# A change to a kernel

A Trainium2 kernel in Tile. Each change is traced through the code before it is run; then its result is given, and at the end why.

## The inputs

From the reference program:

~~~python
D_MODEL = 1024
BATCH = 1
SEQ = 4096
DEPTH = 1
ATTN_HEADS = 8
ATTN_KV_HEADS = 2
ATTN_HEAD_DIM = 64
Q_PER_KV = ATTN_HEADS // ATTN_KV_HEADS
WINDOW = 128
ATTN_BLOCK = WINDOW
ATTN_WIDTH = ATTN_HEADS * ATTN_HEAD_DIM
KV_WIDTH = ATTN_KV_HEADS * ATTN_HEAD_DIM
HGRN_HEADS = 4
HGRN_KEY_DIM = 128
HGRN_VAL_DIM = 128
HGRN_WIDTH = HGRN_HEADS * HGRN_VAL_DIM
HGRN_KEY_WIDTH = HGRN_HEADS * HGRN_KEY_DIM
HGRN_CHUNK = 32
MIX_WIDTH = ATTN_WIDTH + HGRN_WIDTH
IN_SPLITS = [ATTN_WIDTH, KV_WIDTH, KV_WIDTH, HGRN_KEY_WIDTH, HGRN_KEY_WIDTH, HGRN_WIDTH, HGRN_WIDTH]
IN_WIDTH = sum(IN_SPLITS)
N_GROUPS = 4
EXPERTS_PER_GROUP = 8
N_EXPERTS = N_GROUPS * EXPERTS_PER_GROUP
TOP_K = 2
EXPERT_FF = D_MODEL // 4
NORM_EPS = 1e-6
NEG_INF = -1e30
kernel_name = "hymba_swa_sink_hgrn2_hmoe_layer"
_drawn_inputs = setup_inputs
def setup_inputs(seed: int = 0) -> dict:
    key = jax.random.key(seed)
    ks = jax.random.split(key, 24)
    f32 = jnp.float32
    L, D = DEPTH, D_MODEL
    def nrm(k, shape, scale):
        return jax.random.normal(k, shape, f32) * scale
    return {
        "x": nrm(ks[0], (BATCH, SEQ, D), 1.0),
        "c": nrm(ks[1], (BATCH, D), 1.0),
        "ln1_pre": 1.0 + nrm(ks[2], (L, D), 0.02),
        "ln1_post": 1.0 + nrm(ks[3], (L, D), 0.02),
        "ln2_pre": 1.0 + nrm(ks[4], (L, D), 0.02),
        "ln2_post": 1.0 + nrm(ks[5], (L, D), 0.02),
        "w_ada": nrm(ks[6], (L, D, 6 * D), 0.25 * D ** -0.5),
        "b_ada": nrm(ks[7], (L, 6 * D), 0.01),
        "w_in": nrm(ks[8], (L, D, IN_WIDTH), D ** -0.5),
        "attn_sinks": nrm(ks[9], (L, ATTN_HEADS), 0.5),
        "attn_out_norm": 1.0 + nrm(ks[10], (L, ATTN_WIDTH), 0.02),
        "hgrn_lb": nrm(ks[11], (L + 1, HGRN_KEY_WIDTH), 0.1),
        "hgrn_out_norm": 1.0 + nrm(ks[12], (L, HGRN_WIDTH), 0.02),
        "w_out": nrm(ks[13], (L, MIX_WIDTH, D), MIX_WIDTH ** -0.5),
        "w_router_group": nrm(ks[14], (L, D, N_GROUPS), D ** -0.5),
        "b_router_group": nrm(ks[15], (L, N_GROUPS), 0.01),
        "w_router_expert": nrm(ks[16], (L, D, N_EXPERTS), D ** -0.5),
        "b_router_expert": nrm(ks[17], (L, N_EXPERTS), 0.01),
        "w_exp_gate": nrm(ks[18], (L, N_EXPERTS, D, EXPERT_FF), D ** -0.5),
        "w_exp_up": nrm(ks[19], (L, N_EXPERTS, D, EXPERT_FF), D ** -0.5),
        "w_exp_down": nrm(ks[20], (L, N_EXPERTS, EXPERT_FF, D), EXPERT_FF ** -0.5),
    }
def setup_inputs(seed=0):
    import zlib
    import numpy as np
    out = dict(_drawn_inputs(seed))
    spreads = {}
    factors = {'ln1_pre': 4.386,
     'ln1_post': 5.681,
     'ln2_post': 29.891,
     'attn_sinks': 26.608,
     'attn_out_norm': 5.927,
     'hgrn_lb': 8.0,
     'hgrn_out_norm': 7.603,
     'b_router_group': 8.0,
     'b_router_expert': 5.51}
    for name, (base, spread) in spreads.items():
        noise = np.random.default_rng([zlib.crc32(name.encode()), seed]).standard_normal(out[name].shape)
        drawn = base * np.exp(spread * noise) if base else spread * noise
        out[name] = __import__('jax').numpy.asarray(drawn.astype(out[name].dtype))
    for name, factor in factors.items():
        out[name] = (out[name] * factor).astype(out[name].dtype)
    return out
~~~

## The kernel

This version passes the check below. Parts that the changes do not touch are left out, as marked.

~~~python
import math
from contextlib import ExitStack
import concourse.bass as bass
import concourse.tile as tile
from concourse import mybir
from concourse.masks import make_identity
from concourse._compat import with_exitstack
F32 = mybir.dt.float32
F16 = mybir.dt.float16
FR = mybir.dt.float32r
BF = mybir.dt.bfloat16
I32 = mybir.dt.int32
# ... lines 13 to 17 left out
PSUM = bass.MemoryType.PSUM
DRAM = bass.MemoryType.DRAM
P = 128
D = 1024
# ... lines 22 to 24 left out
class Clock:
    DMA = 360.0
    LAG = {"PE": 110.0, "Activation": 150.0, "DVE": 127.0, "Pool": 100.0, "dma": 150.0}
    def __init__(self):
        self.at, self.wr, self.use, self.slot, self.count, self.last, self.tags = {}, {}, {}, {}, {}, {}, {}
# ... lines 30 to 54 left out
    def place(self, t):
# ... lines 56 to 60 left out
        self.last[slot] = t.name
        self.wr[t.name] = []
    def note(self, ins):
        eng, op = str(ins.engine).split(".")[-1], str(ins.opcode)
        rd = [s for s in map(self.span, ins.ins) if s]
# ... lines 66 to 133 left out
WAIT = "wait"
# ... lines 135 to 137 left out
    def add(self, line, first=False):
        self.live.insert(0 if first else len(self.live), [line, self.clock.at.get("PE", 0.0), False, ()])
# ... lines 140 to 158 left out
    def run(self, line=None):
# ... lines 160 to 174 left out
class Ring:
# ... lines 176 to 186 left out
    def take(self):
        return (yield from take([self]))[1]
    def drop(self, *tiles):
        self.gone.update(t.tensor.name for t in tiles)
def take(rings):
    while True:
        R = next((R for R in rings if R.free()), None)
        if R is None:
            yield WAIT
            continue
        yield [R.next()[1]]
        if R.free():
            pool, name, bufs = R.next()
            t = pool.tile(R.shape, R.dt, name=name, bufs=bufs)
            R.out.append(t.tensor.name)
            R.clock.place(t.tensor)
            return R, t
# ... lines 204 to 207 left out
    def tile(self, shape, dt):
        n = 1
        for d in shape[1:]:
            n *= d
        words = -(-n * SIZE.get(dt, 4) // 4)
        self.used += words
        t = self.flat[:shape[0], self.used - words:self.used].bitcast(dt)
        dims = "abcd"[:len(shape) - 1]
        return t.rearrange("p (%s) -> p %s" % (" ".join(dims), " ".join(dims)), **dict(zip(dims[1:], shape[2:])))
class Layer:
    def __init__(self, tc, a, T):
        self.caps = self.CAPS
        self.clock = Clock()
        self.tc, self.nc, self.a, self.T = tc, self.clock.wrap(tc.nc), a, T
# ... lines 222 to 229 left out
    def no_dep(self, ins, kind, reason):
        for j in self.issued.get(kind, []):
            self.tc.declare_no_dep(ins.ins, j.ins, reason=reason)
    def copy(self, dst, src, scale=None):
        at, n = self.clock.at, src.free_size()
        if at.get("Activation", 0.0) + n / 1.2 + 50 <= at.get("DVE", 0.0) + n / 0.96 + 66:
            return self.nc.scalar.activation(dst, src, AF.Copy, scale=1.0 if scale is None else scale)
        if scale is None:
            return self.nc.vector.tensor_copy(dst, src)
        return self.nc.vector.tensor_scalar_mul(dst, src, scale)
    def mul(self, dst, a, b, late):
        at, n = self.clock.at, dst.free_size()
        late = late or at.get("Pool", 0.0) + 2.15 * n > at.get("DVE", 0.0) + n / 0.96 + 1500
        (self.nc.vector if late else self.nc.gpsimd).tensor_tensor(dst, a, b, op=ALU.mult)
    def scatter(self, dst, idx, src, kind, reason, **kw):
        self.nc.gpsimd.memset(self.spacer, 0.0)
        i = self.nc.gpsimd.indirect_dma_start(
            out=dst, out_offset=bass.IndirectOffsetOnAxis(ap=idx, axis=0), in_=src, in_offset=None, **kw)
        self.no_dep(i, kind, reason)
        self.issued.setdefault(kind, []).append(i)
        return i
    def gather(self, dst, src, idx, **kw):
        return self.nc.gpsimd.indirect_dma_start(
            out=dst, out_offset=None, in_=src, in_offset=bass.IndirectOffsetOnAxis(ap=idx, axis=0), **kw)
    def rstd(self, pool, ss, n, width, name, bufs=None, also=None):
        nc, m = self.nc, ss.shape[0]
        v = pool.tile([P, n], F32, name=name + "v", bufs=bufs)[:m]
        if also is None:
# ... lines 258 to 263 left out
    def setup(self, ctx):
        tc, nc = self.tc, self.nc
        self.dram = ctx.enter_context(tc.tile_pool(name="dram", bufs=1, space=DRAM))
        NT, T = self.NT, self.T
        d = self.dram
        self.hg_d = [d.tile([P, 512], F32, name=f"hg_d{i}") for i in range(NT)]
# ... lines 270 to 278 stand in the diff
        self.ident = cst.tile([P, P], F32, name="ident")
        make_identity(nc, self.ident)
        self.mhalf = cst.tile([P, 4], F32, name="mhalf")
        nc.vector.memset(self.mhalf, -0.5)
        self.cum = cst.tile([P, 36], BF, name="cum")
        self.eord = cst.tile([P, 32], I32, name="eord")
        self.place = cst.tile([P, 2, 32], F32, name="place")
        self.pm = cst.tile([32, 32], F32, name="pm")
        self.cap = cst.tile([P, 32], BF, name="cap")
        self.trows = cst.tile([P, 1], I32, name="trows")
        self.spacer = cst.tile([1, 1], F32, name="spacer")
    def pools(self, ctx):
# ... lines 291 to 294 left out
        cst = ctx.enter_context(tc.tile_pool(name="b_c", bufs=1))
# ... lines 296 to 300 left out
        self.nc.scalar.activation(dst_hi, src, AF.Copy, scale=scale)
        self.nc.vector.scalar_tensor_tensor(dst_lo, src, scale, dst_hi, op0=ALU.mult, op1=ALU.subtract)
    def pow2floor(self, t):
        ti = t.bitcast(I32)
        self.nc.vector.tensor_scalar(ti, ti, 0x7F800000, None, op0=ALU.bitwise_and)
    def start(self, ip, w16h, load_x, h_sum, h_norm, h_flip, h_split, consts):
        nc, a, it, sw, isw, bA, bB, bnd = self.nc, self.a, self.it, self.sw, self.isw, self.bA, self.bB, self.bnd
        ps_j, ps_t, ps_s, ps_o = self.ps
        H, NW = 256, 4
# ... lines 310 to 312 left out
        nc.scalar.dma_start(bt[:, 0], a["b_ada"][0, 0:D].rearrange("(k p) -> p k", p=P))
        nc.scalar.dma_start(bt[:, 1], a["b_ada"][0, D:2 * D].rearrange("(k p) -> p k", p=P))
        nc.scalar.dma_start(bt[:, 2], a["ln1_pre"][0].rearrange("(k p) -> p k", p=P))
        wav = a["w_ada"][0].rearrange("(p k) n -> p k n", k=KC)
        order = "aawawxawawawawaww"
        was, wss, done, rows = [], [], {"a": 0, "w": 0}, []
        queue = list(order)
# ... lines 320 to 335 left out
                    wss.append(ip.tile([P, 2048], F32, name="ws", bufs=NW))
# ... lines 337 to 354 left out
        def ada(c):
            if c % 2 == 0:
                rows.append((ps_s, ps_j)[c // 4].tile([1, 2, H], F32, name=("ps_s", "ps_j")[c // 4]))
# ... lines 358 to 449 left out
    def g_side(self, mp, pool, w16a):
# ... lines 451 to 454 left out
        H = 256
# ... lines 456 to 538 left out
    def out_scales(self, mp, load, loaded, no):
# ... lines 540 to 557 left out
        rows = am[:, :KC * n].rearrange("p (k i) -> p k i", i=n)
# ... lines 559 to 587 left out
    def sweep1(self, w16a):
        tc, nc, a, T = self.tc, self.nc, self.a, self.T
        NB = 2 * P
        NBLK = T // NB
        with ExitStack() as ctx:
            ent = ctx.enter_context
            cst = ent(tc.tile_pool(name="m_cst", bufs=1))
# ... lines 595 to 644 left out
            def h_sum(b):
# ... lines 646 to 648 left out
                for t in range(2):
                    junk = (hT[:, 2 * t:2 * t + 2].rearrange("p k u n -> p (k u n)") if b else
# ... lines 651 to 655 left out
            def h_flip(b, kk):
                pt = st["pt", b, kk] = ps_t.tile([P, 2, NB], F32, name="ps_t")
# ... lines 658 to 667 left out
                    nc.vector.tensor_scalar(hf[:, k2], st["pt", b, kk][:, k2], bA[:, k:k + 1], bB[:, k:k + 1],
                                            op0=ALU.mult, op1=ALU.add)
# ... lines 670 to 838 left out
                    Sn = hg.tile([P, 4, P], F32, name="S", bufs=2)
# ... lines 840 to 867 left out
            with tc.tile_pool(name="i_p", bufs=1) as ip:
# ... lines 869 to 873 left out
            S0 = hg.tile([P, 4, P], F32, name="S", bufs=2)
# ... lines 875 to 963 left out
    def g_wo(self):
# ... lines 965 to 976 left out
        for k in range(KC):
            ws = staged[k]
# ... lines 979 to 985 left out
    def sweep2(self, w16a):
        tc, nc, a, T, NT = self.tc, self.nc, self.a, self.T, self.NT
        NB = 2 * P
        NBLK = T // NB
        RB = 4
        batch = [RB * i for i in range(NT // RB)] + [NT - 2, NT]
        c16, st = self.c16, self.st2
        with ExitStack() as ctx:
            ent = ctx.enter_context
            cst = ent(tc.tile_pool(name="n_cst", bufs=1, reuse_waits="tile"))
# ... lines 996 to 1006 left out
            down, idi = const([P, 8], F32, "down"), const([P, NT], I32, "idi")
# ... lines 1008 to 1016 left out
            for i, t in ((1, A2), (2, B2), (0, G1)):
                nc.sync.dma_start(t, self.mod_d[i].to_broadcast([P, D]))
            nc.sync.dma_start(br[:, 0:4], self.bcast(a["b_router_group"], 4))
            nc.sync.dma_start(br[:, 4:36], self.bcast(a["b_router_expert"], 32))
            def g_const():
                jp = op.tile([P, P], I32, name="xr")
# ... lines 1023 to 1027 left out
                nc.gpsimd.iota(down, pattern=[[-1, 8]], base=8, channel_multiplier=0,
# ... lines 1029 to 1052 left out
                nc.scalar.activation(wr16[:, :, 0], wr, AF.Copy, scale=rs[:, 6:7])
                yield
                nc.vector.scalar_tensor_tensor(wr16[:, :, 1], wr, rs[:, 6:7], wr16[:, :, 0],
                                               op0=ALU.mult, op1=ALU.subtract)
# ... lines 1057 to 1067 stand in the diff
                for r in range(32):
                    nc.gpsimd.memset(self.cap[:, r:r + 1], float(self.caps[r]))
                st["fill"] = True
            def g_attn(n):
# ... lines 1072 to 1075 left out
                mix = op.tile([P, D], F32, name="mix")
# ... lines 1077 to 1128 left out
                def tr(g, kb):
# ... lines 1130 to 1132 left out
                    pt = ps_t.tile([P, 4, P], F32, name="ps_t")
# ... lines 1134 to 1174 left out
                for kk in (1, 0):
# ... lines 1176 to 1180 left out
                    pt = ps_t.tile([P, 4, P], F32, name="ps_t")
# ... lines 1182 to 1208 left out
            def g_post(n):
# ... lines 1210 to 1227 left out
                if late:
                    junk = op.tile([P, D], F32, name="mix")
                else:
                    hT = at.tile([P, 2, KC, P], F16, name="h2T", bufs=2)
                    junk = hT[:, 0].rearrange("p k n -> p (k n)")
# ... lines 1233 to 1245 left out
                def half(kk):
                    yield [h2, "ps_t"]
                    pt = ps_t.tile([P, 4, P], F32, name="ps_t")
# ... lines 1249 to 1254 left out
                if late:
                    other = half(1)
# ... lines 1257 to 1283 left out
                pl = ps_s.tile([P, 2, 36], F32, name="ps_s")
# ... lines 1285 to 1293 left out
            def g_route(m):
# ... lines 1295 to 1297 left out
                n0, B = batch[m], batch[m + 1] - batch[m]
                def tile(shape, dt, name, bufs=1):
                    return st["end", m].tile(shape, dt) if end else rt.tile(shape, dt, name=name, bufs=bufs)
# ... lines 1301 to 1304 left out
                def first(dst, s, v, vmax, n, fi):
# ... lines 1306 to 1319 left out
                gm = tile([P, 6, RB], F32, "gm")[:, :, :B]
                sf = tile([P, 3, RB], F32, "sf")[:, :, :B]
# ... lines 1322 to 1326 left out
                g1 = tile([P, RB, 4], F32, "g1")[:, :B]
                yield from first(g1, sf[:, 2], l4, gm[:, 0], 4, fi)
                nc.scalar.activation(ge, ge, AF.Exp)
                yield
                et = big[:, 0, :B].rearrange("p b (e g) -> p b e g", g=4)
                nc.vector.tensor_tensor(et, lg[:, :, 4:36].rearrange("p b (g e) -> p b e g", g=4),
                                        g1[:, :, None, :].to_broadcast([P, B, 8, 4]), op=ALU.mult)
                yield
                nc.vector.tensor_reduce(es, et, axis=AX.X, op=ALU.add)
                nc.vector.tensor_reduce(gm[:, 1], ge, axis=AX.X, op=ALU.add)
                for c in range(2):
                    yield
                    nc.vector.tensor_reduce(gm[:, 2 + c], es, axis=AX.X, op=ALU.max)
                    if c == 0:
                        nc.vector.reciprocal(gm[:, 1], gm[:, 1])
                    yield
                    yield from first(o8[:, c], sf[:, c], es, gm[:, 2 + c], 8, fi)
# ... lines 1344 to 1347 left out
                oh = (st["lgs", m].rearrange("p b e -> p (b e)").bitcast(BF)[:, :64 * RB]
                      .rearrange("p (c b e) -> p c b e", c=2, e=32)[:, :, :B])
                for c in range(2):
                    nc.vector.tensor_tensor(oh[:, c].rearrange("p b (g e) -> p b g e", g=4),
                                            g1.rearrange("p b (g o) -> p b g o", o=1).to_broadcast([P, B, 4, 8]),
                                            o8[:, c][:, :, None, :].to_broadcast([P, B, 4, 8]), op=ALU.mult)
                mm = tile([P, RB, 36], BF, "mm")[:, :B]
# ... lines 1355 to 1360 left out
                pr = ps_s.tile([P, RB, 36], F32, name="ps_s")[:, :B]
                nc.tensor.matmul(pr, before, mm, start=True, stop=False)
                nc.tensor.matmul(pr, ones, cum[:, None, :].to_broadcast([P, B, 36]), start=False, stop=B == 1)
                for j in range(B - 1):
# ... lines 1365 to 1371 stand in the diff
                    nc.vector.tensor_reduce(cs, mm.rearrange("p b e -> p e b"), axis=AX.X, op=ALU.add)
                nc.scalar.activation(gm[:, 3], gm[:, 3], AF.Exp)
                for c in range(2):
                    nc.vector.scalar_tensor_tensor(sf[:, c], sf[:, 2], 8.0, sf[:, c], op0=ALU.mult, op1=ALU.add)
                nc.vector.tensor_scalar(sf[:, 2], sf[:, 2], -float(T), float(4 * T), op0=ALU.mult, op1=ALU.add)
                nc.vector.tensor_scalar(sf[:, 0:2], sf[:, 0:2], -float(T), float(40 * T), op0=ALU.mult, op1=ALU.add)
                ev = big[:, :, :B]
# ... lines 1379 to 1383 left out
                for c in range(2):
                    nc.vector.tensor_reduce(gm[:, 4 * c], ev[:, c], axis=AX.X, op=ALU.add)
                nc.vector.tensor_reduce(gm[:, 5], g1, axis=AX.X, op=ALU.add)
                yield
# ... lines 1388 to 1393 stand in the diff
                nc.vector.tensor_scalar_add(gm[:, 4], gm[:, 3], 1.0)
                yield
                nc.vector.reciprocal(gm[:, 4], gm[:, 4])
                yield
                nc.vector.tensor_mul(pl[:, :, 0, 2], gm[:, 1], gm[:, 4])
                yield
                nc.vector.tensor_mul(pl[:, :, 1, 2], pl[:, :, 0, 2], gm[:, 3])
                nc.vector.tensor_add(cum, cum, cs)
                if m == max(0, NT // RB - 2):
# ... lines 1403 to 1406 left out
                for b in range(B):
                    for c in range(2):
                        self.scatter(self.tab_d, sl[:, c, b:b + 1], pl[:, b, c], "tab", "other rows of the table")
                        yield rest
                    self.scatter(self.list_d, sl[:, 2, b:b + 1], idi[:, n0 + b:n0 + b + 1], "list",
                                 "other rows of the list")
# ... lines 1413 to 1417 left out
            def g_order():
# ... lines 1419 to 1422 left out
                ei, ef = cut(32, 2, I32), cut(32, 2)
# ... lines 1424 to 1429 left out
                pi, pj, pt = cut(P, 1, I32), cut(P, 1), cut(P, 1)
# ... lines 1431 to 1442 left out
                same, gl = cut(32, 32), cut(32, 4)
# ... lines 1444 to 1505 left out
            w = rt.tile([P, 2, RB, 32], F32, name="big").rearrange("p c b e -> p (c b e)")[:32, :P]
            nc.vector.tensor_copy(w, counts().to_broadcast([32, P]))
            pv = ps_s.tile([P, 32], F32, name="ps_s")
            nc.tensor.matmul(pv, w, self.pm, start=True, stop=True)
            nc.vector.tensor_copy(self.place[:, 1], pv)
    CAPS = (384,384,384, 368, 352, 352, 320, 272, 384, 352, 336, 304, 304, 288, 256, 256,
            352, 304, 304, 288, 272, 256, 256, 256, 320, 288, 256, 256, 256, 256, 256, 256)
    def order(self, cp, rp, rps):
        nc, T, NT = self.nc, self.T, self.NT
        cnt = self.place[:, 1]
        one = rp.tile([P, 32], F32, name="one")
        nc.vector.memset(one, 1.0)
        ov = rp.tile([P, 32], F32, name="ov")
        nc.vector.tensor_sub(ov, cnt, self.cap)
        nc.vector.tensor_scalar(ov, ov, 0.0, 127.0, op0=ALU.max, op1=ALU.add)
        oi = rp.tile([P, 32], I32, name="oi")
# ... lines 1522 to 1524 left out
        oc = self.oc = rp.tile([P, 33], F32, name="oc")
        nc.vector.memset(oc[:, 0:1], 0.0)
        nc.vector.tensor_tensor_scan(oc[:, 1:33], one, ov, 0.0, ALU.mult, ALU.add)
        self.nover = cp.tile([P, 1], I32, name="nover")
        nc.vector.tensor_copy(self.nover, oc[:, 32:33])
        gsz = rp.tile([P, 4], F32, name="gsz")
        nc.vector.tensor_reduce(gsz, cnt.rearrange("p (g e) -> p g e", e=8), axis=AX.X, op=ALU.add)
        gbase = self.gbase = cp.tile([P, 5], F32, name="gbase")
# ... lines 1533 to 1543 stand in the diff
        yield
        self.yrow = cp.tile([P, P], I32, name="yrow")
        nc.vector.tensor_tensor(self.yrow.rearrange("p (g n) -> p g n", g=4),
                                pt[:, 1].rearrange("p (g n) -> p g n", g=4),
                                gbase[:, 0:4].rearrange("p (g o) -> p g o", o=1).to_broadcast([P, 4, 32]),
# ... lines 1549 to 1556 stand in the diff
        nc.gpsimd.iota(pi, pattern=[[0, 1]], base=0, channel_multiplier=1)
        pidx = rp.tile([P, 1], F32, name="pidx")
        nc.vector.tensor_copy(pidx, pi)
        gt = rp.tile([P, 33], F32, name="gt")
        nc.vector.tensor_scalar(gt, oc, pidx, None, op0=ALU.is_gt)
        oh = rp.tile([P, 32], F32, name="oh")
        nc.vector.tensor_sub(oh, gt[:, 1:33], gt[:, 0:32])
        st = rp.tile([P, 32], F32, name="st")
        nc.vector.tensor_scalar(st, oc[:, 0:32], pidx, -128.0, op0=ALU.subtract, op1=ALU.mult)
        nc.vector.tensor_add(st, st, self.cap)
        nc.vector.scalar_tensor_tensor(st, eid, float(T), st, op0=ALU.mult, op1=ALU.add)
        o2 = rp.tile([P, 3, 32], F32, name="o2")
        nc.vector.tensor_mul(o2[:, 0], oh, eid)
        nc.vector.tensor_mul(o2[:, 1], oh, st)
        nc.vector.tensor_tensor(o2[:, 2].rearrange("p (g e) -> p g e", g=4),
                                oh.rearrange("p (g e) -> p g e", g=4),
                                self.gbase[:, 0:4].rearrange("p (g o) -> p g o", o=1).to_broadcast([P, 4, 8]),
                                op=ALU.mult)
        o2s = rp.tile([P, 3], F32, name="o2s")
# ... lines 1576 to 1578 left out
    def list_rows(self, cp, rp):
        nc, T, NT = self.nc, self.T, self.NT
        gbase = self.gbase
        q = rp.tile([P, NT], F32, name="q")
# ... lines 1583 to 1585 left out
        gid = rp.tile([P, 4], F32, name="gid")
        gi = rp.tile([P, 4], I32, name="gi")
        nc.vector.tensor_scalar(gi, self.eord.rearrange("p (g e) -> p g e", e=8)[:, :, 0], 3, None,
                                op0=ALU.logical_shift_right)
        yield
        nc.vector.tensor_copy(gid, gi)
# ... lines 1592 to 1607 stand in the diff
        yield
        row = rp.tile([P, NT], F32, name="row")
        nc.vector.tensor_scalar(row, q, gid[:, 0:1], None, op0=ALU.add)
        step = rp.tile([P, 3], F32, name="step")
        nc.vector.tensor_sub(step, gid[:, 1:4], gid[:, 0:3])
        for i in range(3):
            t = rp.tile([P, NT], F32, name="tq")
            nc.vector.tensor_scalar(t, q, gbase[:, i + 1:i + 2], step[:, i:i + 1], op0=ALU.is_ge, op1=ALU.mult)
# ... lines 1616 to 1618 left out
        self.lrow = cp.tile([P, NT], I32, name="lrow")
        nc.vector.tensor_copy(self.lrow, row)
    def experts(self):
        tc, nc, a, T, NT = self.tc, self.nc, self.a, self.T, self.NT
        caps = self.caps
        CM = max(P, *caps)
        wv = [a[k][0].rearrange("e (p k) f -> (e p) (k f)", p=P) for k in ("w_exp_gate", "w_exp_up")]
        wv.append(a["w_exp_down"][0].rearrange("e (p k) f -> (e p) (k f)", p=P))
        with ExitStack() as ctx:
            ent = ctx.enter_context
            ws_p = ent(tc.tile_pool(name="e_ws", bufs=1, reuse_waits="tile"))
            cp = ent(tc.tile_pool(name="e_c", bufs=1, reuse_waits="tile"))
            wp = ent(tc.tile_pool(name="e_w", bufs=1, reuse_waits="tile"))
            xg_p = ent(tc.tile_pool(name="e_xg", bufs=1, reuse_waits="tile"))
            xT_p = ent(tc.tile_pool(name="e_xT", bufs=1, reuse_waits="tile"))
            ap_ = ent(tc.tile_pool(name="e_a", bufs=2, reuse_waits="tile"))
            yp = ent(tc.tile_pool(name="e_y", bufs=1, reuse_waits="tile"))
            fp = ent(tc.tile_pool(name="e_f", bufs=1, reuse_waits="tile"))
            ps_g = ent(tc.tile_pool(name="ps_g", bufs=4, space=PSUM, reuse_waits="tile"))
            ps_x = ent(tc.tile_pool(name="ps_x", bufs=2, space=PSUM, reuse_waits="tile"))
            ps_d = ent(tc.tile_pool(name="ps_d", bufs=2, space=PSUM, reuse_waits="tile"))
            WS = Ring(self.clock, ws_p, [P, 2048], F32, "ws", 3, [(fp, "ws3", 1)])
            W = Ring(self.clock, wp, [P, 2048], FR, "w", 8)
            XG = Ring(self.clock, xg_p, [P, D], F32, "xg", 4)
            YY = Ring(self.clock, fp, [P, 2 * D], F32, "yy", 2)
            XT = Ring(self.clock, xT_p, [P, 2, CM], FR, "xT", 13)
            Y = Ring(self.clock, yp, [P, D], F32, "y", 3)
# ... lines 1646 to 1662 left out
            def x_chunk(xc, xg, k, C):
                yield ["ps_x"]
                px = ps_x.tile([P, CM], F32, name="ps_x")
# ... lines 1666 to 1670 left out
            def gate_up(xT, w, C, r=None, end=(), last=False):
                ps = []
                for i in range(2):
                    pg = ps_g.tile([P, CM], F32, name="ps_g")[:, :C]
                    for k in range(KC):
                        if r is not None and i == 0:
# ... lines 1677 to 1683 left out
                        if last and i:
                            XT.drop(xT[k])
                        yield 0
                    W.drop(*end[i:i + 1])
                    ps.append(pg)
                    if i == 0:
                        th = self.th = ap_.tile([P, CM], F32, name="th")[:, :C]
# ... lines 1691 to 1697 stand in the diff
                    for f in range(2):
                        yield [avs[f]]
                        for n, (u, v) in enumerate(((0, 0), (1, 0), (0, 1))):
                            nc.tensor.matmul(pd, avs[f][:, u, j * P:j * P + m], wd[f][:, v, c * 512:(c + 1) * 512],
                                             start=(f == 0 and n == 0), stop=(f == 1 and n == 2))
# ... lines 1703 to 1713 stand in the diff
                self.scatter(a["out"][0], rows, y, "out", "rows of other tokens", compute_op=ALU.add,
                             bounds_check=T - 1, oob_is_err=False)
            def run(g):
                while True:
# ... lines 1718 to 1721 left out
            def load_w(r, i, e):
                t = yield from WS.take()
                nc.sync.dma_start(t, wv[i].rearrange("(e p) n -> e p n", p=P)[bass.ds(e, 1)]
                                  .rearrange("e p n -> (e p) n"))
                st["ws", r, i] = t
            tile_n = [-(-c // P) for c in caps]
            def load_x(r, j, x):
                m = min(P, caps[r] - j * P)
                self.gather(x[:m], self.h2_d, self.tokid[:m, 4 * r + j:4 * r + j + 1])
# ... lines 1731 to 1739 left out
            rp = ent(tc.tile_pool(name="r_p", bufs=1, reuse_waits="tile"))
            steps = self.order(cp, rp, ps_x)
            next(steps)
            n_over = nc.values_load(self.nover[0:1, 0:1], min_val=0, max_val=P)
            with tc.For_i(0, n_over, 1) as it:
                pidx = self.over(rp)
                of = fp.tile([P, 3], F32, name="of")
                nc.sync.dma_start(of, self.over_d[bass.ds(it, 1), :].to_broadcast([P, 3]))
                oi = fp.tile([P, 4], I32, name="oi")
# ... lines 1749 to 1755 stand in the diff
                x = run(XG.take())
                self.gather(x, self.h2_d, oi[:, 3:4])
                xT, avs = [], []
                wl = [run(W.take()) for _ in range(4)]
                ws = [run(YY.take()) for i in range(2)]
                for i in range(2):
                    self.gather(ws[i], wv[i], oi[:, 0:1])
                for k in range(KC):
                    xT.append(run(XT.take()))
                    run(x_chunk(xT[k], [x], k, P))
                def split(t, i, f):
                    v, part = pieces(t, ws[i % 2], i, f)
# ... lines 1768 to 1771 left out
                for f in range(2):
                    run(gate_up(xT, [split(wl[2 * f + i], i, f) for i in range(2)], P))
                    avs.append(act(*self.gu, P))
                self.gather(ws[0], wv[2], oi[:, 0:1])
                y = run(Y.take())
                run(down(avs, [split(wl[f], 2, f) for f in range(2)], 0, P, y, pf[:, 2:3]))
                nc.gpsimd.indirect_dma_start(
                    out=self.y_d, out_offset=bass.IndirectOffsetOnAxis(ap=oi[:, 2:3], axis=0), in_=y,
                    in_offset=None, bounds_check=2 * T - 1, oob_is_err=False)
                for ring in (W, XG, XT, Y, YY):
# ... lines 1782 to 1784 left out
            for j in range(tile_n[0]):
                load_x(0, j, run(XG.take()))
            run(steps)
            eord = cp.tile([P, 32], I32, name="eord")
            nc.gpsimd.tensor_copy(eord, self.eord)
            G2 = cp.tile([P, D], F32, name="G2")
            nc.scalar.dma_start(G2, self.mod_d[3].to_broadcast([P, D]))
# ... lines 1792 to 1802 left out
            def g_hi():
                for r, i, f in places:
                    while ("ws", r, i) not in st:
                        yield WAIT
                    ws = st["ws", r, i]
# ... lines 1808 to 1814 left out
            def g_lo():
                for n in range(2 * len(places)):
                    while len(lows) <= n:
                        yield WAIT
                    r, i, f, ws, w, t, p, end = lows[n]
# ... lines 1820 to 1825 left out
            def g_x():
                yield 8000.0
                for r in range(1, 32):
                    for j in range(tile_n[r]):
                        x = yield from XG.take()
# ... lines 1831 to 1833 left out
            def g_xT():
                for r in range(32):
                    while ("xg", r, tile_n[r] - 1) not in st:
                        yield WAIT
                    xg = [st["xg", r, j] for j in range(tile_n[r])]
                    yield xg
                    for k in range(KC):
                        xc = yield from XT.take()
                        yield from x_chunk(xc, xg, k, caps[r])
                        st["xT", r, k] = xc
                    XG.drop(*xg)
            def g_main():
                for r in range(32):
                    C = caps[r]
                    avs = []
                    for f in range(2):
# ... lines 1850 to 1856 left out
                        avs.append(act(*self.gu, C))
                    we.add(g_down(r, avs))
            def g_down(r, avs):
                C = caps[r]
                while ("w", r, 2, 1) not in st:
                    yield WAIT
                wd = [st["w", r, 2, f] for f in range(2)]
                yield [v[1] for v in wd] + [avs[0]]
                for j in range(tile_n[r]):
# ... lines 1866 to 1886 stand in the diff
                nc.scalar.activation(junk, y, AF.Square, accum_out=ss)
                yield
                r = self.rstd(fp, ss, 1, D, name, 4)
# ... lines 1890 to 1899 stand in the diff
                yield from self.list_rows(cp, fp)
                yield
                y = yield from Y.take()
                nc.vector.memset(y, 0.0)
# ... lines 1904 to 1915 stand in the diff
                    st["ti", m] = True
                    yield 3000.0
            def g_fin(m):
                g, i = divmod(m, NT // 4)
                while ("ti", m) not in st or st.get(("left", g), 1):
                    yield WAIT
                if not i:
# ... lines 1923 to 1936 stand in the diff
                nc.vector.tensor_tensor(y0, y0, y1, op=ALU.add)
                yield [yy, "Activation"]
                yield from norm(y0, y1, "rf")
# ... lines 1940 to 1952 stand in the diff
                        yield WAIT
                    for m in range(g * NT // 4, (g + 1) * NT // 4):
                        we.add(g_fin(m))
                        if g < 3:
                            yield 6000.0
            we = Weave(self.clock)
            for line in (g_load(), g_x(), g_hi(), g_lo(), g_xT(), g_list(), g_other(), g_ends()):
                we.add(line)
            we.run(g_main())
            we.finish()
@with_exitstack
def kernel_body(ctx, tc, *args):
    a = dict(zip(_INS + ["out"], args))
    T = a["x"].shape[1]
    ctx.enter_context(tc.manual_schedule())
    L = Layer(tc, a, T)
    L.setup(ctx)
    with tc.tile_pool(name="wa", bufs=1) as wpa:
        w16a = wpa.tile([P, KC, 2, 768], F16, name="w16a")
        with ExitStack() as both:
            L.pools(both)
# ... lines 1974 to 1980 left out
def kernel(**inputs):
# ... lines 1982 to 1988 left out
    for name in _INS:
        a = _np.ascontiguousarray(inputs[name])
        arrays[f"in_{name}_dram"] = a
        args.append(nc.dram_tensor(f"in_{name}_dram", a.shape, _mybir.dt.from_np(a.dtype), kind="ExternalInput").ap())
    for i, (shape, dtype) in enumerate(_OUTS):
        dt = _mybir.dt.from_np(_np.dtype(dtype))
        args.append(nc.dram_tensor(f"out_{i}_dram", shape, dt, kind="ExternalOutput").ap())
# ... lines 1996 to 1999 left out
~~~

## The check

Each version is built for the chip and then run in the instruction-level simulator with its race detector on. The run must end, and the outputs must be finite and agree with the reference within bounds. A version can fail by a data race, a semaphore race, a deadlock, NaN or inf, wrong values, a read of memory that it has not written, or a refusal by the build. The simulator fills memory that was never written with NaN and refuses most reads of bytes that still belong to an earlier tile. Tile gives a tile its slot at its first write; tiles of one tag take their slots in the order in which the code first writes them, while other ready work may be reordered; a deadlock over slots is found when the kernel is built.

## Change 1, to the kernel above

~~~diff
--- before.py
+++ after.py
@@ -270,9 +270,9 @@
         self.hT_d = [d.tile([P, KC, 2, 2 * P], F16, name=f"hT_d{i}") for i in range(NT // 2)]
         self.mod_d = [d.tile([1, D], F32, name=f"mod_d{i}") for i in range(4)]
         self.h2_d = d.tile([T, D], F32, name="h2_d")
-        self.tab_d = d.tile([32 * T, 3], F32, name="tab_d")
+        self.tab_d = d.tile([32 * T, 4], F32, name="tab_d")
         self.list_d = d.tile([4 * T, 1], I32, name="list_d")
-        self.y_d = d.tile([2 * T, D], F32, name="y_d")
+        self.y_d = d.tile([4 * T, D], F32, name="y_d")
         self.over_d = d.tile([P, 3], F32, name="over_d")
         self.issued = {}
         cst = self.cst = ctx.enter_context(tc.tile_pool(name="cst", bufs=1))
@@ -1057,11 +1057,10 @@
                 st["const"] = True
                 yield ["Pool"]
                 fill = op.tile([P, D], F32, name="xr")
-                nc.gpsimd.memset(fill, float(16 * T))
+                nc.gpsimd.memset(fill, float(40 * T))
                 v = self.tab_d.rearrange("(p n) o -> p (n o)", p=P)
-                for c in range(0, 96 * T // P, D):
-                    n = min(96 * T // P - c, D)
-                    nc.sync.dma_start(v[:, c:c + n], fill[:, :n])
+                for c in range(0, 128 * T // P, D):
+                    nc.sync.dma_start(v[:, c:c + D], fill)
                 filli = op.tile([P, T // 32], I32, name="xr")
                 nc.gpsimd.memset(filli, 0)
                 nc.sync.dma_start(self.list_d.rearrange("(p n) o -> p (n o)", p=P), filli)
@@ -1365,7 +1364,7 @@
                     nc.tensor.matmul(pr[:, j + 1:], ones, mm[:, j:j + 1].to_broadcast([P, B - 1 - j, 36]),
                                      start=False, stop=j == B - 2)
                 nc.vector.tensor_sub(gm[:, 3], gm[:, 3], gm[:, 2])
-                pl = tile([P, RB, 2, 3], F32, "pl2", 2)[:, :B]
+                pl = tile([P, RB, 2, 4], F32, "pl2", 2)[:, :B]
                 nc.vector.tensor_copy(pl[:, :, :, 0], bc(idi[:, n0:n0 + B], 2))
                 cs = tile([P, 36], BF, "cs")
                 with nc.allow_low_precision("small integers"):
@@ -1388,6 +1387,7 @@
                 sl = tile([P, 3, RB], I32, "sl", 2)[:, :, :B]
                 for c in range(2):
                     nc.vector.tensor_tensor(sl[:, c], sf[:, c], gm[:, 4 * c], op=ALU.add)
+                    nc.vector.tensor_tensor(pl[:, :, 1 - c, 3], sf[:, c], gm[:, 4 * c], op=ALU.add)
                 nc.vector.tensor_tensor(sl[:, 2], sf[:, 2], gm[:, 5], op=ALU.add)
                 for c in range(2):
                     nc.vector.tensor_scalar(pl[:, :, c, 1], gm[:, 5], 2.0, float(c), op0=ALU.mult, op1=ALU.add)
@@ -1533,11 +1533,11 @@
         nc.vector.memset(gbase[:, 0:1], 0.0)
         nc.vector.tensor_tensor_scan(gbase[:, 1:5], one[:, 0:4], gsz, 0.0, ALU.mult, ALU.add)
         yield
-        trow = rp.tile([P, P, 3], F32, name="trow")
+        trow = rp.tile([P, P, 4], F32, name="trow")
         self.gather(trow.rearrange("p c o -> p (c o)"), self.tab_d.rearrange("(r c) o -> r (c o)", c=P), self.trows)
         yield
-        pt = rps.tile([P, 3, P], F32, name="ps_x")
-        for o in range(3):
+        pt = rps.tile([P, 4, P], F32, name="ps_x")
+        for o in range(4):
             nc.tensor.transpose(pt[:, o], trow[:, :, o], self.ident)
         self.tokid = cp.tile([P, P], I32, name="tok")
         nc.vector.tensor_scalar_min(self.tokid, pt[:, 0], float(T - 1))
@@ -1549,8 +1549,10 @@
                                 op=ALU.add)
         self.wgt = cp.tile([P, P], F32, name="wgt")
         nc.vector.tensor_copy(self.wgt, pt[:, 2])
-        self.last = cp.tile([P, 2, 4], I32, name="last")
-        nc.vector.tensor_copy(self.last, pt[:, 0:2, P - 4:])
+        self.last = cp.tile([P, 2, 8], I32, name="last")
+        nc.vector.tensor_copy(self.last, pt[:, 0:2, P - 8:])
+        self.mate = cp.tile([P, 8], F32, name="mate")
+        nc.vector.tensor_copy(self.mate, pt[:, 3, P - 8:])
     def over(self, rp):
         nc, T, oc, eid = self.nc, self.T, self.oc, self.place[:, 0]
         pi = rp.tile([P, 1], I32, name="pi")
@@ -1592,16 +1594,36 @@
         yield
         out = self.last[:, 1]
         nc.vector.tensor_scalar(out, out, 1, None, op0=ALU.logical_shift_right)
-        other = cp.tile([P, 4], I32, name="other")
-        nc.vector.tensor_scalar(other, self.yrow[:, P - 4:], 1, None, op0=ALU.bitwise_xor)
-        yield
-        of = rp.tile([P, 2, 4], F32, name="of4")
+        other = cp.tile([P, 8], I32, name="other")
+        nc.vector.tensor_scalar(other, self.yrow[:, P - 8:], 1, None, op0=ALU.bitwise_xor)
+        yield
+        of = rp.tile([P, 4, 8], F32, name="of4")
         nc.vector.tensor_copy(of[:, 0], out)
         nc.vector.tensor_copy(of[:, 1], other)
-        yield
-        nc.vector.scalar_tensor_tensor(out, gid[:, 3:4].to_broadcast([P, 4]), float(T), of[:, 0],
+        nc.vector.tensor_copy(of[:, 2], self.last[:, 0])
+        nc.vector.tensor_copy(of[:, 3, 0:4], self.yrow[:, P - 8:P - 4])
+        both, in_ = rp.tile([P, 2, 4], F32, name="both"), rp.tile([P, 2, 4], F32, name="in")
+        for i in range(2):
+            nc.vector.scalar_tensor_tensor(both[:, i], self.place[:, 0, 31 - i:32 - i].to_broadcast([P, 4]), -float(T),
+                                           self.mate[:, 4 * i:4 * i + 4], op0=ALU.mult, op1=ALU.add)
+        yield
+        nc.vector.tensor_scalar(in_, both, 0.0, None, op0=ALU.is_ge)
+        nc.vector.scalar_tensor_tensor(out, gid[:, 3:4].to_broadcast([P, 8]), float(T), of[:, 0],
                                        op0=ALU.mult, op1=ALU.add)
-        nc.vector.tensor_scalar_min(other, of[:, 1], float(2 * T - 1))
+        nc.vector.tensor_scalar_min(of[:, 1], of[:, 1], float(2 * T - 1))
+        self.row30 = cp.tile([P, 4], I32, name="row30")
+        nc.vector.tensor_scalar_add(self.row30, of[:, 3, 0:4], float(2 * T))
+        yield
+        for i in range(2):
+            nc.vector.scalar_tensor_tensor(both[:, i], both[:, i], float(self.caps[31 - i]), in_[:, i],
+                                           op0=ALU.is_lt, op1=ALU.mult)
+        yield
+        nc.vector.scalar_tensor_tensor(self.last[:, 0, 0:4], both[:, 0], float(T), of[:, 2, 0:4],
+                                       op0=ALU.mult, op1=ALU.add)
+        nc.vector.scalar_tensor_tensor(of[:, 1, 4:8], both[:, 1], float(2 * T), of[:, 1, 4:8],
+                                       op0=ALU.mult, op1=ALU.add)
+        yield
+        nc.vector.tensor_copy(other, of[:, 1])
         self.other = other
         yield
         nc.vector.scalar_tensor_tensor(gid, gid, float(T), gbase[:, 0:4], op0=ALU.mult, op1=ALU.subtract)
@@ -1691,7 +1713,7 @@
                         nc.scalar.activation(th, pg, AF.Tanh, scale=0.5)
                         nc.vector.scalar_tensor_tensor(th, th, 1.0, pg, op0=ALU.add, op1=ALU.mult)
                 self.gu = ps
-            def down(avs, wd, j, m, y, wgt, other=None):
+            def down(avs, wd, j, m, y, wgt, other=None, total=None):
                 for c in range(2):
                     yield ["ps_d"]
                     pd = ps_d.tile([P, 512], F32, name="ps_d")[:m]
@@ -1703,11 +1725,14 @@
                     v = slice(c * 512, c * 512 + 512)
                     if other is None:
                         self.copy(y[:m, v], pd, wgt)
+                        if total is not None:
+                            nc.vector.scalar_tensor_tensor(total[:m, v], pd, wgt, total[:m, v],
+                                                           op0=ALU.mult, op1=ALU.add)
                     else:
                         nc.vector.scalar_tensor_tensor(y[:m, v], pd, wgt, other[:m, v], op0=ALU.mult, op1=ALU.add)
             def put_y(y, rows, m, kind):
                 i = self.scatter(self.y_d, rows, y[:m], "y", "rows of other pairs",
-                                 bounds_check=2 * T - 1, oob_is_err=False)
+                                 bounds_check=(4 if kind == "y4" else 2) * T - 1, oob_is_err=False)
                 self.issued.setdefault(kind, []).append(i)
                 self.no_dep(i, "yr", "rows of earlier groups")
             def put_out(y, rows):
@@ -1749,7 +1774,7 @@
                 nc.vector.scalar_tensor_tensor(oi[:, 0:1], of[:, 0:1], 128.0, pidx, op0=ALU.mult, op1=ALU.add)
                 nc.vector.tensor_add(oi[:, 1:2], of[:, 1:2], pidx)
                 nc.vector.tensor_scalar_min(oi[:, 1:2], oi[:, 1:2], float(32 * T - 1))
-                pf = fp.tile([P, 3], F32, name="pf")
+                pf = fp.tile([P, 4], F32, name="pf")
                 self.gather(pf, self.tab_d, oi[:, 1:2])
                 nc.vector.tensor_add(oi[:, 2:3], pf[:, 1:2], of[:, 2:3])
                 nc.vector.tensor_scalar_min(oi[:, 3:4], pf[:, 0:1], float(T - 1))
@@ -1866,21 +1891,30 @@
                     m = min(P, C - j * P)
                     y = yield from Y.take()
                     wgt = self.wgt[:m, 4 * r + j:4 * r + j + 1]
-                    if r < 31:
+                    if r < 30:
                         yield from down(avs, [v[0] for v in wd], j, m, y, wgt)
                         we.add(g_put(y, r, j, m))
                         continue
-                    while ("other", j) not in st:
+                    while ("other", r, j) not in st:
                         yield WAIT
-                    o = st["other", j]
+                    o = st["other", r, j]
+                    if r == 30:
+                        yield from down(avs, [v[0] for v in wd], j, m, y, wgt, None, o)
+                        we.add(g_put(y, r, j, m))
+                        junk = yield from XT.take()
+                        we.add(g_last(o, junk.rearrange("p u c -> p (u c)").bitcast(BF)[:, :D], r, j, m))
+                        continue
                     yield from down(avs, [v[0] for v in wd], j, m, y, wgt, o)
-                    we.add(g_last(y, o, j, m), first=True)
+                    we.add(g_last(y, o, r, j, m), first=True)
                 W.drop(*(v[1] for v in wd))
             def g_put(y, r, j, m):
                 yield [y]
-                put_y(y, self.yrow[:m, 4 * r + j:4 * r + j + 1], m, "y%d" % (r // 8))
+                g = 4 if r == 30 else r // 8
+                rows = self.row30[:m, j:j + 1] if r == 30 else self.yrow[:m, 4 * r + j:4 * r + j + 1]
+                put_y(y, rows, m, "y%d" % g)
                 Y.drop(y)
-                st["left", r // 8] = st.get(("left", r // 8), sum(tile_n[r // 8 * 8:min(r // 8 * 8 + 8, 31)])) - 1
+                n = tile_n[30] if r == 30 else sum(tile_n[8 * g:min(8 * g + 8, 30)])
+                st["left", g] = st.get(("left", g), n) - 1
             def norm(y, junk, name):
                 m = y.shape[0]
                 ss = fp.tile([P, 1], F32, name="s" + name, bufs=4)[:m]
@@ -1890,10 +1924,13 @@
                 yield [r, "DVE"]
                 nc.vector.scalar_tensor_tensor(y, y, r, G2[:m], op0=ALU.mult, op1=ALU.mult)
                 yield
-            def g_last(y, o, j, m):
+            def g_last(y, o, r, j, m):
                 yield [y]
                 yield from norm(y[:m], o[:m], "rl")
+                j += 4 * (r - 30)
                 put_out(y[:m], self.last[:m, 0, j:j + 1])
+                if r == 30:
+                    XG.drop(y)
             ti = cp.tile([P, NT], I32, name="ti")
             def g_list():
                 yield 12000.0
@@ -1904,12 +1941,13 @@
                 none = fp.tile([P, 1], I32, name="none")
                 nc.vector.memset(none, T)
                 yield
-                for j in range(tile_n[31]):
-                    m = min(P, caps[31] - j * P)
-                    put_y(y, self.yrow[:m, P - 4 + j:P - 3 + j], m, "y3")
-                    self.scatter(self.list_d, self.last[:m, 1, j:j + 1], none[:m], "none", "other rows of the list",
-                                 bounds_check=4 * T - 1, oob_is_err=False)
-                    yield 3000.0
+                for r in (30, 31):
+                    for j in range(tile_n[r]):
+                        m, i = min(P, caps[r] - j * P), 4 * (r - 30) + j
+                        put_y(y, self.yrow[:m, P - 8 + i:P - 7 + i], m, "y3")
+                        self.scatter(self.list_d, self.last[:m, 1, i:i + 1], none[:m], "none",
+                                     "the same in rows of the list", bounds_check=4 * T - 1, oob_is_err=False)
+                        yield 3000.0
                 Y.drop(y)
                 for m in range(NT):
                     self.gather(ti[:, m:m + 1], self.list_d, self.lrow[:, m:m + 1])
@@ -1923,14 +1961,16 @@
                     yield 5000.0
                 rings = [YY]
                 if g == 3:
-                    while ("other", tile_n[31] - 1) not in st:
+                    while ("ws", 31, 2) not in st:
                         yield WAIT
-                    rings += [WS, W]
+                    rings += [WS]
+                    if ("w", 31, 2, 1) in st:
+                        rings += [W]
                 R, yy = yield from take(rings)
                 yv = yy.bitcast(F32)
                 rd = nc.sync.dma_start(yv, self.y_d[2 * P * m:2 * P * (m + 1), :].rearrange("(t c) d -> t (c d)", c=2))
-                for h in range(g + 1, 4):
-                    self.no_dep(rd, "y%d" % h, "rows of later groups")
+                for h in range(g + 1, 5):
+                    self.no_dep(rd, "y%d" % h, "rows of later groups, or apart")
                 self.issued.setdefault("yr", []).append(rd)
                 yield [yy, "DVE"]
                 y0, y1 = yv[:, :D], yv[:, D:]
@@ -1940,13 +1980,14 @@
                 put_out(y0, ti[:, m:m + 1])
                 R.drop(yy)
             def g_other():
-                while st.get(("left", 3), 1):
-                    yield WAIT
-                for j in range(tile_n[31]):
-                    m = min(P, caps[31] - j * P)
-                    o = yield from XG.take()
-                    self.gather(o[:m], self.y_d, self.other[:m, j:j + 1])
-                    st["other", j] = o
+                for r in (30, 31):
+                    while st.get(("left", r - 27), 1):
+                        yield WAIT
+                    for j in range(tile_n[r]):
+                        m, i = min(P, caps[r] - j * P), 4 * (r - 30) + j
+                        o = yield from XG.take()
+                        self.gather(o[:m], self.y_d, self.other[:m, i:i + 1])
+                        st["other", r, j] = o
             def g_ends():
                 for g in range(4):
                     while ("left", g) not in st:
~~~

### Trace

1. The hunks, in order (T = 4096, NT = 32, caps[30] = caps[31] = 256, so tile_n = 2 for both).
- `tab_d` [32T,3] becomes [32T,4]; `y_d` [2T,D] becomes [4T,D].
- Table fill value 16T becomes 40T; the fill loop covers 128T/P columns.
- `pl` gains column 3, written as `pl[:, :, 1-c, 3]`, the mate pair's table row.
- `trow` and `pt` (tag ps_x) become 4 wide; `last` becomes [P,2,8]; `mate` is new.
- `list_rows`: `other` becomes 8 wide; `both`, `in_`, `row30` are new; `last[:,0,0:4]` is rewritten.
- `down` gains `total`; `put_y` gains a "y4" bound of 4T-1; `pf` becomes 4 wide.
- `g_down`, `g_put`, `g_last`: rank 30 gets its own finishing path with an XT `junk`.
- `g_list` zeroes rows and clears list entries for ranks 30 and 31.
- `g_fin`: new wait and ring choice, `no_dep` extended to "y4".
- `g_other` gathers for both ranks.

2. Fill and shapes. `tab_d` holds 32·4096·4/128 = 4096 floats per partition. The loop `range(0, 4096, 1024)` makes four DMAs, at 0, 1024, 2048 and 3072, which cover it exactly. `pt` [P,4,128] fp32 is 2048 B, one bank, and each transpose writes 128 columns. `pl[:, :, 0, 3]` and `pl[:, :, 1, 3]` are both written by the c loop before the scatter. Values stay below 40T = 163840, exact in fp32. The growth in SBUF is a few hundred bytes for most tiles, and 512 B for `trow`; the total cannot be formed from the printed lines.

3. Index columns. `wgt` and `yrow` use column 4r+j, so rank 30 is columns 120..123 = P-8.., and rank 31 is P-4.. . Thus `last[.., 0:4]`, `mate[:, 0:4]` and `other[:, 0:4]` belong to rank 30, and 4:8 to rank 31. For i=0, `both[:,0]` = `mate[0:4]` − T·`place[:,0,31]`: does the mate of a rank-30 pair lie in rank 31's expert? For i=1, `mate[4:8]` is tested against rank 30's expert. The test 0 ≤ both < cap leaves overflow pairs out. For empty slots, 40T − e·T ≥ 9T exceeds the cap, so both = 0. `both` and `in_` are written before their reads.

4. Four of the cases.
- Rank 30 with an ordinary mate: the mate's y row is gathered into `o`; `total` = pd·wgt + o; `g_last` norms it and adds it to `out`.
- Rank 30 with a mate in 31: `last[:,0,0:4]` += T, so `put_out` drops the row by `bounds_check=T - 1`. The y goes to `row30` = yrow + 2T.
- Rank 31 with a mate in 30: `other` = (yrow^1) + 2T, which equals the mate's `row30` row, written under the "y4" bound.
- Empty slots: yrow ≥ 40T, so row30 ≥ 42T is dropped. `other` is clamped to 2T−1, a row written by a put, by the zeroing, or by the overflow loop.
The values come out consistent, and both list entries are set to T so `g_fin` does not add those tokens again.

5. Trace-time waits. `g_other` r=30 waits on ("left",3), whose count is now `sum(tile_n[24:30])`, matching the r<30 puts. r=31 waits on ("left",4), counted down from `tile_n[30]` = 2 by `g_put` with g = 4. Is XG (4 slots) enough? Rank 31's `xg` takes 2 slots until `g_xT` drops them, and `o` for rank 30 takes 2. In `g_last(o, junk, ...)` the parameter `y` is `o`, so `XG.drop(y)` frees it. Rank 31's two `o` then fit. The XT `junk` tiles are never dropped: 2 of 13, leaving 11 for rank 31's 8 chunks, which `gate_up` drops. `junk` [P,2,384] FR viewed as BF gives 1536 columns ≥ D, and its first access is the Square write. `g_fin` g=3 takes WS only after ("ws",31,2) is loaded, and W only after the last weight tile exists, so no weight load starves. No cycle shows.

6. New instruction in `down`. `self.copy(y[:m, v], pd, wgt)` may run on ScalarE while the new `scalar_tensor_tensor` reads the same `pd` on VectorE. The Trainium skill, PSUM — Partial Sum Buffer, states that two readers on one bank and quadrant collide. Both reads are of one tile, and Tile serializes same-bank accesses of two engines within a tensor, which closes it. The operands are one PSUM input, one SBUF input and an SBUF pointer scalar, all from partition 0, which is legal.

7. `y_d` accesses and the removed orderings. `scatter` drops edges between writes of kind "y", and `put_y` drops edges to "yr" reads. The `g_other` gathers carry no `no_dep`, so they follow every earlier put, and the y4 puts follow the rank-30 gathers. The y4 writes hit rows ≥ 2T. `g_fin` reads rows 2Pm..2P(m+1) < 2T, for m = 24..31 up to 8191, so the added `no_dep` on "y4" separates disjoint bytes. The zero puts (kind "y3") hit the rank-30 and rank-31 rows below 2T, which no other put writes now. Those rows are distinct per pair.

8. `list_d` scatters of kind "none". The line `self.no_dep(i, kind, reason)` in `scatter` removes the edge from each "none" scatter to every earlier one. Before the change only rank 31 was scattered. Each token appears once per expert, so the rows were distinct ("other rows of the list"). Now the row is gid3·T + (pair column >> 1), that is the token's position in its group list, `gm[:, 5]`, shared by both pairs of a token. A token routed to both rank 30's and rank 31's experts has the same row in scatter i ∈ {0,1} and in scatter i ∈ {4,5}; the new reason reads "the same in rows of the list". Are these two ordered? The `spacer` memset orders nothing between DMAs, and `yield 3000.0` is trace-time only. The Trainium skill, DMA: Bandwidth & Descriptors, states that two DMAs on one queue are not ordered without a completion wait. Do such tokens exist? Both experts are in the last group, `both` exists to handle this case, and top-2 within a group of several hundred tokens over 8 experts makes some likely. So two unordered DMA writes land on the same 4 bytes of DRAM, both with the value T. Whether `declare_no_dep` applies to the detector is not printed.

9. Weighing. Shapes, banks, rings and values close in steps 2 to 7. The one open place is step 8: same-address writes to `list_d` from two scatters whose edge is explicitly removed. The data are identical, so the output would be right, but the check counts unordered accesses to the same memory. It depends on the routing producing a token in both ranks and on the detector counting equal-valued writes. The forecast is a data race on `list_d`, with a pass as the next most likely result.

Verdict before the run: it fails with a data race (chance of passing: 42 in 100).

### Result

The version failed with a data race.

~~~text
RaceCondition: Single-core race (core 0)
WRITE(list_d_113) without proper synchronization with prior op WRITE(list_d_113) that updates DMASW2_49 to 240, but this WRITE only waited on DMASW2_49 >= 224. Both are SDMA packets (numbered per (queue, engine) ring, over the whole run, in the order their producers registered them): prior is packet #108 on SWDGE queue 0 (qPoolDynamic) engine 1; current is packet #114 on SWDGE queue 0 (qPoolDynamic) engine 0: different SDMA engines of one queue, and nothing but a waited semaphore orders packets across engines. Remedy: wait the earlier DMA's semaphore before issuing the later one, or keep every [cut]
Prior Instruction I-23719 :  PL DMACopy wait:S[DVE_49]>=3298 out=[dt.int32@list_d_113_set:[[1, 16384], [1, 1]]] in=[dt.int32@none_23685_set:[[1, 128], [1, 1]], dt.int32@last_23266_set+8:[[16, 128], [1, 1]], R[Pool_val_16383_23717]] queue=qPoolDynamic mode=Copy oob_is_err=False cce_op=AluOpType.bypass single_packet=False ant_dge_precooked=False  update:S[DMASW2_49]+=16
Current Instruction I-23808 :  PL DMACopy wait:S[DMASW0_49]>=240 out=[dt.int32@list_d_113_set:[[1, 16384], [1, 1]]] in=[dt.int32@none_23685_set:[[1, 128], [1, 1]], dt.int32@last_23266_set+12:[[16, 128], [1, 1]], R[Pool_val_16383_23806]] queue=qPoolDynamic mode=Copy oob_is_err=False cce_op=AluOpType.bypass single_packet=False ant_dge_precooked=False  update:S[DMASW0_49]+=16
  Fil
~~~

## Trying a fix

Step 8 found it. Prior I-23719 reads `last_23266_set+8`, which is `last[:m, 1, 0:1]` of rank 30; current I-23808 reads `+12`, rank 31's `last[:m, 1, 4:5]`. Kind "none" removed their edge, so a wait is needed between ranks; splitting the kind by rank supplies it.

~~~diff
--- before.py
+++ after.py
@@ -1946,6 +1946,6 @@
                         m, i = min(P, caps[r] - j * P), 4 * (r - 30) + j
                         put_y(y, self.yrow[:m, P - 8 + i:P - 7 + i], m, "y3")
-                        self.scatter(self.list_d, self.last[:m, 1, i:i + 1], none[:m], "none",
-                                     "the same in rows of the list", bounds_check=4 * T - 1, oob_is_err=False)
+                        self.scatter(self.list_d, self.last[:m, 1, i:i + 1], none[:m], "none%d" % r,
+                                     "other rows of the list", bounds_check=4 * T - 1, oob_is_err=False)
                         yield 3000.0
                 Y.drop(y)
~~~

Within one rank a token occurs once, so "other rows of the list" holds again. The scatters of rank 31 no longer meet those of rank 30 in `issued`, so they keep their write-after-write edges and wait for both. Names, tiles and rings are unchanged, and the waits point only to earlier DMAs, so no deadlock is expected. The main risk is a second fault in the rank 30 path that the race hid. Chance of passing: 84 in 100.

The patched version passed the check.

The run confirms the ordering between ranks, and with it the rank 30 path on these inputs; the patched version was not run on a chip. The patch cures the fault and keeps the whole change. It gives up the overlap of rank 31's list scatters with rank 30's. The other place is `list_rows`: where `both[:, 0]` is 1, `self.last[:, 1, 0:4]` could be pushed past `bounds_check=4 * T - 1`.

## Why change 1 failed

Two DMAs that write the same bytes need an order between them, such as a waited semaphore. The Trainium skill, DMA: Bandwidth & Descriptors, says that nothing orders DMAs across engines and that one queue does not order their writes. In the original kernel the same `no_dep` was sound, because only rank 31 was scattered and one expert holds a token once.

Both writes copy the value T from `none`, so by the code only the checker objects (not run on a chip).

The trace in hindsight. Step 8 decided it, with the right cause. One phrase in step 2 is false: "Values stay below 40T = 163840". The fill is exactly 40T, and `row30` of an empty slot reaches at least 42T = 172032, still exact in fp32. Step 2 also overstates the growth in SBUF "for most tiles": apart from `trow`, no tile that the diff widens grows by more than the 96 B of `of4`. Step 4's "both list entries" is loose: a token has one entry in `list_d`, which both of its pairs name, as step 8 says.

The result settles step 9's two doubts: such a token exists, and equal-valued writes count. Step 8's "Both experts are in the last group" rested on the left-out `g_order`. The first run stopped at the race, so it said nothing of the "y4" path or of the `total` line in `down`. The patched version leaves both as the change wrote them and passes, which agrees with steps 4, 6 and 7.

To carry over. When more scatters join a kind whose mutual dependencies are declared away, recompute the destination rows of each and check whether two of them can name the same row with no other wait to order them. Equal data does not excuse the missing wait in this check.
